# A change to a kernel

A Trainium2 kernel in raw Bass. Each change is traced through the code before it is run; then its result is given, and at the end why.

## The inputs

From the reference program:

~~~python
D_MODEL = 1024
BATCH = 1
SEQ = 1024
DEPTH = 2
CHUNK = 64
HEAD_DIM = 64
RMS_EPS = 1e-6
NEG_INF = -1e30
N_HEADS_A = (D_MODEL // 2) // HEAD_DIM
LEFT_CHUNKS_A = 8
REL_CLIP_A = 256
N_HEADS_B = (D_MODEL // 2) // HEAD_DIM
N_KV_B = max(1, N_HEADS_B // 4)
WINDOW_B = 128
BAND_B = WINDOW_B // CHUNK
T5_BUCKETS = 32
T5_MAX_DIST = 128
D_QA = N_HEADS_A * HEAD_DIM
D_QB = N_HEADS_B * HEAD_DIM
D_KVB = N_KV_B * HEAD_DIM
D_IN_AB = 3 * D_QA + D_QB + 2 * D_KVB
D_AB = D_QA + D_QB
SPLITS_AB = (D_QA, 2 * D_QA, 3 * D_QA, 3 * D_QA + D_QB, 3 * D_QA + D_QB + D_KVB)
GMLP_BLOCK = 128
C_GROUPS = 8
C_WIDTH = D_MODEL
D_FF_DENSE = ((8 * D_MODEL // 3 + 255) // 256) * 256
N_EXPERTS = 8
TOP_K = 2
D_FF_EXPERT = 7 * D_MODEL // 2
kernel_name = "hybrid_chunk_stream_encoder"
_drawn_inputs = setup_inputs
def setup_inputs(seed: int = 0) -> dict:
    key = jax.random.key(seed)
    ks = jax.random.split(key, 24)
    f32 = jnp.float32
    d = D_MODEL
    def nrm(k, shape, scale):
        return jax.random.normal(k, shape, f32) * scale
    def gain(k, n):
        return 1.0 + 0.02 * jax.random.normal(k, (n,), f32)
    return {
        "x": nrm(ks[0], (BATCH, SEQ, d), 1.0),
        "norm1_l0": gain(ks[1], d),
        "w_in_l0": nrm(ks[2], (d, D_IN_AB), d ** -0.5),
        "rel_bias_a_l0": nrm(ks[3], (N_HEADS_A, 2 * REL_CLIP_A + 1), 0.1),
        "sinks_b_l0": nrm(ks[4], (N_HEADS_B,), 0.5),
        "w_out_l0": nrm(ks[5], (D_AB, d), D_AB ** -0.5),
        "norm2_l0": gain(ks[6], d),
        "ffn_gate_l0": nrm(ks[7], (d, D_FF_DENSE), d ** -0.5),
        "ffn_up_l0": nrm(ks[8], (d, D_FF_DENSE), d ** -0.5),
        "ffn_down_l0": nrm(ks[9], (D_FF_DENSE, d), D_FF_DENSE ** -0.5),
        "norm1_l1": gain(ks[10], d),
        "w_in_l1": nrm(ks[11], (d, 2 * C_WIDTH), d ** -0.5),
        "v_norm_l1": gain(ks[12], C_WIDTH),
        "w_spatial_l1": nrm(ks[13], (C_GROUPS, GMLP_BLOCK, GMLP_BLOCK), GMLP_BLOCK ** -0.5),
        "b_spatial_l1": 1.0 + 0.1 * jax.random.normal(ks[14], (C_GROUPS, GMLP_BLOCK), f32),
        "w_out_l1": nrm(ks[15], (C_WIDTH, d), C_WIDTH ** -0.5),
        "norm2_l1": gain(ks[16], d),
        "router_l1": nrm(ks[17], (d, N_EXPERTS), d ** -0.5),
        "exp_gate_l1": nrm(ks[18], (N_EXPERTS, d, D_FF_EXPERT), d ** -0.5),
        "exp_up_l1": nrm(ks[19], (N_EXPERTS, d, D_FF_EXPERT), d ** -0.5),
        "exp_down_l1": nrm(ks[20], (N_EXPERTS, D_FF_EXPERT, d), D_FF_EXPERT ** -0.5),
        "t5_bias": nrm(ks[21], (T5_BUCKETS, N_HEADS_B), 0.1),
        "final_norm": gain(ks[22], d),
    }
def setup_inputs(seed=0):
    import zlib
    import numpy as np
    out = dict(_drawn_inputs(seed))
    spreads = {}
    factors = {'norm1_l0': 4.27,
     'rel_bias_a_l0': 2.74,
     'sinks_b_l0': 8.0,
     'v_norm_l1': 49.698,
     'final_norm': 22.537,
     'norm2_l0': 8.0,
     'norm1_l1': 4.22,
     'b_spatial_l1': 3.507,
     'norm2_l1': 16.334,
     't5_bias': 3.315}
    for name, (base, spread) in spreads.items():
        noise = np.random.default_rng([zlib.crc32(name.encode()), seed]).standard_normal(out[name].shape)
        drawn = base * np.exp(spread * noise) if base else spread * noise
        out[name] = __import__('jax').numpy.asarray(drawn.astype(out[name].dtype))
    for name, factor in factors.items():
        out[name] = (out[name] * factor).astype(out[name].dtype)
    return out
~~~

## The kernel

This version passes the check below. Parts that the changes do not touch are left out, as marked.

~~~python
from contextlib import ExitStack
import numpy as np
import concourse.bass as bass
from concourse import mybir
F32 = mybir.dt.float32
F32R = mybir.dt.float32r
U32 = mybir.dt.uint32
I32 = mybir.dt.int32
ALU = mybir.AluOpType
ACT = mybir.ActivationFunctionType
AX = mybir.AxisListType
P = 128
D = 1024
T = 1024
KD = D // P
HALF = T // 2
NT = T // P
CHUNK = 64
HD = 64
NEG = -1e30
EPS = 1e-6
LEFT_A, LEFT_B = 8, 1
TILES_A = (LEFT_A + 2) * CHUNK // P
TILES_B = 2
REL_CLIP = 256
PAIRS_A = PAIRS_B = 4
F_DENSE = 2816
F_EXP = 3584
NE = 8
NG = 8
CAP = 384
WIDTHS = (240, 256, 272, 288, 304, 336, CAP)
PIECES = -(-T // CAP)
NCAND = PIECES * NE
SLOTS = 2 * T + CAP
def t5_onehot():
    width = P + TILES_B * P - 1
    rel = TILES_B * P - 1 - np.arange(width)
    n = np.abs(rel)
    large = 8 + (np.log(np.maximum(n, 1).astype(np.float32) / np.float32(8))
                 / np.float32(np.log(128 / 8)) * np.float32(8)).astype(np.int32)
    large = np.minimum(large, 15)
    bucket = np.where(rel < 0, 16, 0) + np.where(n < 8, n, large)
    return (bucket[None, :] == np.arange(32)[:, None]).astype(np.float32)
EXT_A = P + TILES_A * P - 1
EXT_B = P + TILES_B * P - 1
def build(nc, io):
    ctx = ExitStack()
    with ctx:
        def sem(name):
            return ctx.enter_context(nc.semaphore(name))
        def sb(name, shape, dt=F32, scope=ctx):
            return scope.enter_context(nc.sbuf_tensor(name, shape, dt))
        wraw = sb("wraw", [P, 4, 1024])
        wh = sb("wh", [P, 4, 1024], F32R)
        wl = sb("wl", [P, 4, 1024], F32R)
        ident = sb("ident", [P, P])
        ones = sb("ones", [P, P])
        gains = sb("gains", [P, 4, KD])
        epsc = sb("epsc", [P, 1])
        gate = sb("gate", [P, 2, NT])
        slot = sb("slot", [P, 2, NT], U32)
        itab = sb("itab", [1, 3, NCAND + 1], I32)
        nitem = sb("nitem", [1, 1], I32)
        ps = ctx.enter_context(nc.psum_tensor("ps", [P, 8 * 512], F32))
        def bank(b, n=512, off=0):
            return ps[:, 512 * b + off:512 * b + off + n]
        scope = ExitStack()
        qh, ql, kh, kl = (sb(n, [P, T], F32R, scope) for n in ("qh", "ql", "kh", "kl"))
        vh, vl = (sb(n, [P, NT, P], F32R, scope) for n in ("vh", "vl"))
        scope.close()
        scope = ExitStack()
        hT = sb("hT", [P, KD, T], F32, scope)
        scope.close()
        scope = ExitStack()
        xg = sb("xg", [P, CAP // P, D], F32, scope)
        ybuf = sb("ybuf", [P, 4, CAP], F32, scope)
        yst = sb("yst", [P, CAP // P, 512], F32, scope)
        tokl = sb("tokl", [P, CAP // P], U32, scope)
        scope.close()
        s0 = ExitStack()
        sb("under_q", [P, 2 * T], F32, s0)
        relr = sb("relr", [8, 2 * REL_CLIP + 1], F32, s0)
        col8 = sb("col8", [8, 1], F32, s0)
        extA = sb("extA", [8, EXT_A], F32, s0)
        t5s = sb("t5s", [32, 8], F32, s0)
        onehot = sb("onehot", [32, EXT_B], F32, s0)
        extB = sb("extB", [8, EXT_B], F32, s0)
        never = sb("never", [CHUNK, 8, P], F32, s0)
        s0.close()
        vv = sb("vv", [P, NT, D])
        s1 = ExitStack()
        xh, xl = (sb(n, [P, KD, T], F32R, s1) for n in ("xh", "xl"))
        yT = sb("yT", [P, KD, T], F32, s1)
        s1a = ExitStack()
        sq = sb("sq", [P, 2, HALF], F32, s1a)
        tb = sb("tb", [P, 2, HALF], F32, s1a)
# ... lines 98 to 108 left out
        s1b.close()
        s1.close()
        s2 = ExitStack()
        st = sb("st", [P, 2, HALF], F32, s2)
        xdh, xdl = (sb(n, [P, KD, HALF], F32R, s2) for n in ("xdh", "xdl"))
        ah, al = (sb(n, [P, F_DENSE // P, HALF], F32R, s2) for n in ("ah", "al"))
        s2.close()
        s3 = ExitStack()
        sb("under_xh_xl_yT", [P, 3 * KD * T], F32, s3)
        vgain = sb("vgain", [P, D], F32, s3)
        vgh, vgl = (sb(n, [P, NT, P], F32R, s3) for n in ("vgh", "vgl"))
        ut = sb("ut", [P, T], F32, s3)
        wsh, wsl = (sb(n, [P, NG, P], F32R, s3) for n in ("wsh", "wsl"))
        bsp = sb("bsp", [P, NG, P], F32, s3)
        vstat = sb("vstat", [P, 5, NT], F32, s3)
        s3.close()
        s4 = ExitStack()
        sb("under_norm", [P, 3 * KD * T + 6 * HALF], F32, s4)
        rows = sb("rows", [P, 4, 512], F32, s4)
        rw = sb("rw", [P, KD * NE], F32, s4)
        rwh, rwl = (sb(n, [P, KD * NE], F32R, s4) for n in ("rwh", "rwl"))
        below = sb("below", [P, P], F32, s4)
        tokid = sb("tokid", [P, NT], U32, s4)
        iota8 = sb("iota8", [P, NT, NE], F32, s4)
        lg = sb("lg", [P, NT, NE], F32, s4)
        top8 = sb("top8", [P, NT, 8], F32, s4)
        topi = sb("topi", [P, NT, 8], U32, s4)
        topf = sb("topf", [P, NT, 2], F32, s4)
        pick = sb("pick", [P, 2, NT, NE], F32, s4)
        sent = sb("sent", [P, NT, NE], F32, s4)
        place0 = sb("place0", [P, 3, NE], F32, s4)
        before = sb("before", [P, NT + 1, NE], F32, s4)
        place = sb("place", [P, NT, NE], F32, s4)
        placed = sb("placed", [P, 2, NT, NE], F32, s4)
        slotf = sb("slotf", [P, 2, NT], F32, s4)
        gt = sb("gt", [P, 3, NT], F32, s4)
        zlist = sb("zlist", [P, SLOTS // P], U32, s4)
        cand = sb("cand", [1, 6, NCAND], F32, s4)
        icnt = sb("icnt", [1, NCAND + 1], F32, s4)
        eq = sb("eq", [1, NCAND + 1, NCAND], F32, s4)
        itf = sb("itf", [1, 3, NCAND + 1], F32, s4)
        s4.close()
        pk = sq[0:1].rearrange("p a c -> p (a c)")[:, 0:(NCAND + 1) * NCAND].rearrange("p (i c) -> p i c", c=NCAND)
        s5 = ExitStack()
        mst = sb("mst", [P, 2, CAP], F32, s5)
        exh, exl = (sb(n, [P, KD, CAP], F32R, s5) for n in ("exh", "exl"))
        mah, mal = (sb(n, [P, F_EXP // P, CAP], F32R, s5) for n in ("mah", "mal"))
        s5.close()
        s6 = ExitStack()
        fg = sb("fg", [P, D], F32, s6)
        y1, y2, hr, fo = (sb(n, [P, 2, D], F32, s6) for n in ("y1", "y2", "hr", "fo"))
        fstat = sb("fstat", [P, 3, NT], F32, s6)
        s6.close()
        h_d = nc.dram_tensor("h_d", [P, KD, T], F32)
        xrow_d = nc.dram_tensor("xrow_d", [T, D], F32)
        hrow_d = nc.dram_tensor("hrow_d", [T, D], F32)
        yrow_d = nc.dram_tensor("yrow_d", [SLOTS, D], F32)
        tok_d = nc.dram_tensor("tok_d", [SLOTS, 1], U32)
        extA_d = nc.dram_tensor("extA_d", [8, EXT_A], F32)
        extB_d = nc.dram_tensor("extB_d", [8, EXT_B], F32)
        tabA_d = nc.dram_tensor("tabA_d", [8, P, TILES_A * P], F32)
        tabB_d = nc.dram_tensor("tabB_d", [8, P, TILES_B * P], F32)
        raw = [sem(f"raw{j}") for j in range(4)]
        hi_done, lo_done = sem("hi_done"), sem("lo_done")
        unit_used = sem("unit_used")
        past = sem("past")
        cst = sem("cst"); setup_in = sem("setup_in"); ext_ready = sem("ext_ready")
        ext_st = sem("ext_st"); tab_ld = sem("tab_ld")
        tab_st = sem("tab_st"); t5_mm = sem("t5_mm"); gain_in = sem("gain_in")
        x_in = sem("x_in")
        n_sq, n_squ, n_rs, n_rstd = sem("n_sq"), sem("n_squ"), sem("n_rs"), sem("n_rstd")
        n_t, n_hi, n_lo = sem("n_t"), sem("n_hi"), sem("n_lo")
        bank_full, pj_hi, pj_lo = sem("bank_full"), sem("pj_hi"), sem("pj_lo")
        bias_in, sink_in, sink_cp = sem("bias_in"), sem("sink_in"), sem("sink_cp")
        sc, ttr, ex, es, st2, pn = (sem(n) for n in ("sc", "ttr", "ex", "es", "st2", "pn"))
        tr, pt_hi, pt_lo, pv, y_a, y_d = (sem(n) for n in ("tr", "pt_hi", "pt_lo", "pv", "y_a", "y_d"))
        sp_hi, sp_lo, h_in, op_mm, op_add = (sem(n) for n in ("sp_hi", "sp_lo", "h_in", "op_mm", "op_add"))
        r_in, r_hi, r_lo, lg_mm, lg_cp, r_own, rk_mm = (sem(n) for n in ("r_in", "r_hi", "r_lo", "lg_mm", "lg_cp", "r_own", "rk_mm"))
        g_exp, r_cst, slots_ok, items_ok, tok_z, tok_st = (sem(n) for n in ("g_exp", "r_cst", "slots_ok", "items_ok", "tok_z", "tok_st"))
        tr_mm, row_cp, row_st = sem("tr_mm"), sem("row_cp"), [sem(f"row_st{b}") for b in range(4)]
        list_in, x_got, xt_mm, x_hi, x_lo = (sem(n) for n in ("list_in", "x_got", "xt_mm", "x_hi", "x_lo"))
        y_cp, yt_mm, yst_cp, y_st = (sem(n) for n in ("y_cp", "yt_mm", "yst_cp", "y_st"))
        f_in, f_norm, items_done, f_add, f_sq, f_root, f_own, r_own_p = (sem(n) for n in ("f_in", "f_norm", "items_done", "f_add", "f_sq", "f_root", "f_own", "r_own_p"))
        y_z = sem("y_z")
        f_got, f_out = ([sem(f"{n}{b}") for b in range(2)] for n in ("f_got", "f_out"))
        silu_done, mul_done, act_hi, act_lo, y_add = (sem(n) for n in ("silu_done", "mul_done", "act_hi", "act_lo", "y_add"))
        ws_in, ws_masked, ws_hi, ws_lo, g_in, h_st = (sem(n) for n in ("ws_in", "ws_masked", "ws_hi", "ws_lo", "g_in", "h_st"))
        v_gelu, v_sq, v_stat, v_norm, v_hi, v_lo = (sem(n) for n in ("v_gelu", "v_sq", "v_stat", "v_norm", "v_hi", "v_lo"))
        u_gelu, sv_mm, z_add, v_root = (sem(n) for n in ("u_gelu", "sv_mm", "z_add", "v_root")); tabw = sem("tabw")
        def load_units(sp, src, q, c):
            for j in (2 * c, 2 * c + 1):
                if not (isinstance(q, int) and q == 0):
                    sp.wait_ge(lo_done, 4 * q + j - 3)
                sp.dma_start(wraw[:, j], src[:, j - 2 * c]).then_inc(raw[j], 16)
        def hi_part(act, q, j):
            act.wait_ge(raw[j], 16 * q + 16)
            if not (isinstance(q, int) and q == 0):
                act.wait_ge(unit_used, 4 * q + j - 3)
            act.activation(wh[:, j], wraw[:, j], ACT.Copy).then_inc(hi_done, 1)
        def lo_part(dve, q, j):
            dve.wait_ge(hi_done, 4 * q + j + 1)
            dve.tensor_tensor(wl[:, j], wraw[:, j], wh[:, j].bitcast(F32),
                              ALU.subtract).then_inc(lo_done, 1)
        def product(pe, out, a_hi, a_lo, b_hi, b_lo, first, last):
            pe.matmul(out, a_hi, b_hi, start=first, stop=False)
            pe.matmul(out, a_hi, b_lo, start=False, stop=False)
            return pe.matmul(out, a_lo, b_hi, start=False, stop=last)
        def wtile(w, j, k):
            return w[:, j, k * P:(k + 1) * P]
        def squares_act(act, n, src, half):
            cols = slice(half * HALF, half * HALF + HALF)
            for k in range(KD):
                if 8 * n + k - 1 > 0:
                    act.wait_ge(n_squ, 8 * n + k - 1)
                act.activation(sq[:, k % 2], src[:, k, cols], ACT.Square).then_inc(n_sq, 1)
        def sums(n):
            return bank((7, 5)[n % 2])
        def norm_act(act, n, half, dst, whole=None):
            cols = slice(half * HALF, half * HALF + HALF)
            act.wait_ge(n_squ, 8 * n + 8)
            act.activation(rs[:], sums(n), ACT.Sqrt, bias=epsc[:, 0:1], scale=1.0 / D).then_inc(n_rs, 1)
            for k in range(KD):
                act.wait_ge(n_t, 8 * n + k + 1)
                act.activation(dst(0, k), whole[:, k, cols] if whole else tb[:, k % 2], ACT.Copy).then_inc(n_hi, 1)
        def norm_dve(dve, n, src, half, g, dst, whole=None):
            cols = slice(half * HALF, half * HALF + HALF)
            dve.wait_ge(n_rs, n + 1)
            dve.reciprocal(rstd[:], rs[:]).then_inc(n_rstd, 1)
            dve.wait_ge(n_rstd, n + 1)
            def low(k):
                dve.wait_ge(n_hi, 8 * n + k + 1)
                dve.tensor_tensor(dst(1, k), whole[:, k, cols] if whole else tb[:, k % 2], dst(0, k).bitcast(F32), ALU.subtract).then_inc(n_lo, 1)
            for k in range(KD):
                if 8 * n + k - 1 > 0:
                    dve.wait_ge(n_lo, 8 * n + k - 1)
                dve.scalar_tensor_tensor(whole[:, k, cols] if whole else tb[:, k % 2], src[:, k, cols], gains[:, g, k:k + 1], rstd[:],
                                         ALU.mult, ALU.mult).then_inc(n_t, 1)
                if k >= 1:
                    low(k - 1)
            low(KD - 1)
        def norm_pe(pe, n):
            for k in range(KD):
                pe.wait_ge(n_sq, 8 * n + k + 1)
                pe.matmul(sums(n), ones[:], sq[:, k % 2], start=k == 0, stop=k == KD - 1).then_inc(n_squ, 1)
        def xdst(half):
            return lambda part, k: (xh, xl)[part][:, k, half * HALF:half * HALF + HALF]
# ... lines 255 to 275 left out
        def evac_pairs(hi, lo, b):
            if len(hi.shape) == 3:
                return [(bank(b + g).rearrange("p (a c) -> p a c", c=P), hi[:, 4 * g:4 * g + 4], lo[:, 4 * g:4 * g + 4])
                        for g in range(2)]
            return [(bank(b + g), hi[:, g * HALF:g * HALF + HALF], lo[:, g * HALF:g * HALF + HALF]) for g in range(2)]
        def evac_act(act, m, used, hi, lo, b):
            for g, (src, h_, _) in enumerate(evac_pairs(hi, lo, b)):
                if g == 0:
                    act.wait_ge(bank_full, m + 1)
                else:
                    act.wait_ge(unit_used, used)
                act.activation(h_, src, ACT.Copy).then_inc(pj_hi, 1)
        def evac_dve(dve, e, hi, lo, b):
            for g, (src, h_, l_) in enumerate(evac_pairs(hi, lo, b)):
                dve.wait_ge(pj_hi, e + g + 1)
                dve.tensor_tensor(l_, src, h_.bitcast(F32), ALU.subtract).then_inc(pj_lo, 1)
        Y_OUT = bank(7, 256, 256)
        def tiles_of(t, n):
            return min(t + 1, n)
# ... lines 295 to 313 left out
                def output_read():
                    if t >= 1:
                        pe.wait_ge(y_a, 8 * p + t)
                        pe.wait_ge(y_d, 8 * p + t)
# ... lines 318 to 386 left out
        def attend_act(act, p, n, sink):
            if sink:
                act.activation(sinkp[:], sinks[:, bass.ds(2 * (p - PAIRS_A), 2)], ACT.Copy, scale=-1.0).then_inc(sink_cp, 1)
                act.wait_ge(sink_cp, p - PAIRS_A + 1)
            def exps(t, h):
                w = tiles_of(t, n) * P
                act.wait_ge(ttr, 16 * p + 2 * t + h + 1)
                if sink:
                    act.activation(stat[:, 2, h:h + 1], sinkp[:, h:h + 1], ACT.Exp, bias=stat[:, 0, h:h + 1], scale=-1.0)
                act.activation(prob[:, t % 2, h, 0:w], prob[:, t % 2, h, 0:w], ACT.Exp, bias=stat[:, 0, h:h + 1], scale=-1.0,
                               accum_out=stat[:, 1, h:h + 1]).then_inc(ex, 1)
            exps(0, 0)
            exps(0, 1)
            for t in range(NT):
# ... lines 401 to 403 left out
                for h in range(2):
                    act.wait_ge(tr, 16 * p + 2 * t + h + 1)
                    act.activation(pth[:, h, 0:w], bank(4 + 2 * h, w), ACT.Copy).then_inc(pt_hi, 1)
                if t + 1 < NT:
                    exps(t + 1, 0)
                    exps(t + 1, 1)
                act.wait_ge(pv, 8 * p + t + 1)
                act.activation(yT[0:HD, p, t * P:t * P + P], Y_OUT[0:HD, 0:P], ACT.Copy).then_inc(y_a, 1)
        def split_act(act, n):
            if n == 0:
# ... lines 414 to 418 left out
            for k in range(KD):
                act.activation(xh[:, k], yT[:, k], ACT.Copy).then_inc(sp_hi, 1)
        def split_dve(dve, n):
            for k in range(KD):
                dve.wait_ge(sp_hi, 8 * n + k + 1)
                dve.tensor_tensor(xl[:, k], yT[:, k], xh[:, k].bitcast(F32), ALU.subtract).then_inc(sp_lo, 1)
        def out_proj_pe(pe, q0, n):
            with pe.Fori(0, 2) as i:
                proj_qk_pe(pe, i + q0, 0, 0, lambda half, k: pe.wait_ge(sp_lo, KD * n + k + 1))
                for j in range(1, 4):
                    proj_qk_pe(pe, i + q0, j, 2 * j)
                pe.wait_ge(op_add, 8 * i + (16 * n + 8))
        def out_proj_act(act, q0, n):
            with act.Fori(0, 2) as i:
                for j in range(4):
                    hi_part(act, i + (q0 + 1), j)
# ... lines 435 to 446 left out
        def units(eng, q0, phi, n, body, first=0):
            full, rest = divmod(n, 4)
            if full:
                with eng.Fori(0, full) as i:
                    for r in range(4):
                        body(i + (q0 + (phi + r) // 4), (phi + r) % 4, 4 * i + (first + r))
            for r in range(4 * full, n):
                body(q0 + (phi + r) // 4, (phi + r) % 4, first + r)
# ... lines 455 to 469 left out
        def tiles(eng, q0, phi, nf, body):
            with eng.Fori(0, nf // 2) as i:
                for r in range(4):
                    body(i + (q0 + (phi + r) // 4), (phi + r) % 4, 2 * i + r // 2)
        def gate_up_act(act, q0, phi, nf, n, a_hi, f0, buf):
            def body(q, j, f):
# ... lines 476 to 481 left out
                if up:
                    act.wait_ge(mul_done, f + f0 + 3)
                    o = a_hi[:, bass.ds(f, 1), 0:n].rearrange("p a t -> p (a t)")
                    act.activation(o, buf[:, par, 0:n], ACT.Copy).then_inc(act_hi, 1)
            tiles(act, q0, phi, nf, body)
        def gate_up_dve(dve, q0, phi, nf, n, a_hi, a_lo, f0, buf):
# ... lines 488 to 519 left out
        def feed_act(act, q0, phi, n):
            units(act, q0 + 1, phi, n, lambda q, j, u: hi_part(act, q, j))
        def feed_dve(dve, q0, phi, n):
            units(dve, q0 + 1, phi, n, lambda q, j, u: lo_part(dve, q, j))
        def feed_last_act(act, q0, phi, n):
            hi_part(act, q0 + (1 + (phi + n - 1) // 4), (phi + n - 1) % 4)
        def feed_last_dve(dve, q0, phi, n):
            lo_part(dve, q0 + (1 + (phi + n - 1) // 4), (phi + n - 1) % 4)
        def at(u):
            return divmod(u, 4)
        NF_D = F_DENSE // P
        U_DENSE = 32
        PER_DENSE = 3 * NF_D
        Q_V = (U_DENSE + 2 * PER_DENSE) // 4
        Q_U, Q_OUT1, Q_MOE = Q_V + 2, Q_V + 4, Q_V + 6
        def dense_dst(part, k):
            return (xdh, xdl)[part][:, k]
# ... lines 537 to 601 left out
        def mix_act(act):
# ... lines 603 to 608 left out
            act.wait_ge(n_lo, 48)
            act.activation(wsh[:], yT[:, 0].rearrange("p (g i) -> p g i", g=NG), ACT.Copy).then_inc(ws_hi, 1)
            act.wait_ge(h_st, 16)
            for half in range(2):
# ... lines 613 to 620 left out
            with act.Fori(0, 2) as i:
                for j in range(4):
                    if j >= 1:
                        act.wait_ge(sv_mm, 4 * i + j)
                    act.activation(vgh[:], vv[:, :, bass.ds((4 * i + j) * P, P)], ACT.Copy).then_inc(v_hi, 1)
                    hi_part(act, i + (Q_U + 1), j)
                    if j >= 1:
# ... lines 628 to 681 left out
        R_GATE, R_SENT = 6, 7 + NT
        def route_pe(pe):
            norm_pe(pe, 6)
            norm_pe(pe, 7)
            pe.wait_ge(r_lo, 1)
            for t in range(NT):
                pe.wait_ge(n_lo, 56 if t < NT // 2 else 64)
                c = slice(t * P, t * P + P)
                for k in range(KD):
                    e = slice(k * NE, k * NE + NE)
                    mm = product(pe, bank(6, NE, t * NE), xh[:, k, c], xl[:, k, c], rwh[:, e], rwl[:, e], k == 0, k == KD - 1)
            mm.then_inc(lg_mm, 1)
            for b in range(32):
                if b >= 4:
                    pe.wait_ge(row_cp, b - 3)
                src = (yT, hT)[b // 16]
                for i in range(4):
                    mm = pe.transpose(bank(b % 4, P, P * i), src[:, 4 * (b % 2) + i, b % 16 // 2 * P:b % 16 // 2 * P + P], ident[:])
                mm.then_inc(tr_mm, 1)
                if b == 8:
                    pe.wait_ge(r_own, R_SENT)
                    pe.matmul(bank(5, NT * NE), below[:], sent[:].rearrange("p t e -> p (t e)"), start=True, stop=False)
                    pe.matmul(bank(5, NT * NE), ones[:], before[:, 0:NT].rearrange("p t e -> p (t e)"), start=False, stop=True)
                    pe.matmul(bank(4, NE), ones[:], before[:, NT], start=True, stop=True).then_inc(rk_mm, 1)
        def route_act(act):
            act.wait_ge(op_add, 32)
            squares_act(act, 6, hT, 0)
            squares_act(act, 7, hT, 1)
            norm_act(act, 6, 0, xdst(0), yT)
            norm_act(act, 7, 1, xdst(1), yT)
            act.wait_ge(r_in, 16)
            act.activation(rwh[:], rw[:], ACT.Copy).then_inc(r_hi, 1)
            for b in range(32):
                t = b % 16 // 2
                act.wait_ge(tr_mm, b + 1)
                if b >= 4:
                    act.wait_ge(row_st[b % 4], 16 * (b // 4))
                act.activation(rows[:, b % 4], bank(b % 4), ACT.Copy).then_inc(row_cp, 1)
                if b == 6:
                    act.wait_ge(r_own, R_GATE)
                    act.activation(gt[:, 1], gt[:, 0], ACT.Exp).then_inc(g_exp, 1)
                act.wait_ge(row_cp, b + 1)
                act.dma_start((xrow_d, hrow_d)[b // 16][t * P:t * P + P, 512 * (b % 2):512 * (b % 2) + 512],
                              rows[:, b % 4]).then_inc(row_st[b % 4], 16)
        def route_dve(dve):
            norm_dve(dve, 6, hT, 0, 3, xdst(0), yT)
            norm_dve(dve, 7, hT, 1, 3, xdst(1), yT)
            dve.wait_ge(r_hi, 1)
            dve.tensor_tensor(rwl[:], rw[:], rwh[:].bitcast(F32), ALU.subtract).then_inc(r_lo, 1)
            n = [0]
            def own(ins):
                n[0] += 1
                ins.then_inc(r_own, 1)
                dve.wait_ge(r_own, n[0])
# ... lines 736 to 786 left out
            for r, v in enumerate((3, 4, 0)):
                own(dve.tensor_tensor(pk, eq[:], cand[:, v:v + 1].to_broadcast([1, NCAND + 1, NCAND]), ALU.mult))
                own(dve.tensor_reduce(itf[:, r], pk, AX.X, ALU.add))
            dve.tensor_copy(itab[:], itf[:]).then_inc(items_ok, 1)
        def route_pool(pool):
            pool.wait_ge(op_add, 16)
            pool.wait_ge(y_add, 16)
            pool.wait_ge(z_add, 32)
            pool.memset(below[:], 1.0).then_inc(r_own_p, 1)
            pool.memset(zlist[:], 0).then_inc(r_own_p, 1)
            pool.wait_ge(r_own_p, 2)
            pool.affine_select(out=below[:], in_=below[:], compare_op=ALU.is_gt, fill=0.0, base=0,
                               pattern=[[1, P]], channel_multiplier=-1).then_inc(r_cst, 1)
            pool.iota(iota8[:], [[0, NT], [1, NE]], base=0, channel_multiplier=0,
                      allow_small_or_imprecise_dtypes=True).then_inc(r_cst, 1)
            pool.iota(tokid[:], [[P, NT]], base=0, channel_multiplier=1).then_inc(r_cst, 1)
            pool.iota(icnt[:], [[1, NCAND + 1]], base=1, channel_multiplier=0,
                      allow_small_or_imprecise_dtypes=True).then_inc(r_cst, 1)
            pool.memset(gt[:], 0.0).then_inc(r_cst, 1)
            pool.dma_start(rw[:], io["router"]).then_inc(r_in, 16)
            pool.dma_start(tok_d[:].rearrange("(p n) a -> p (n a)", p=P), zlist[:]).then_inc(tok_z, 16)
            pool.wait_ge(tok_z, 16)
            pool.wait_ge(slots_ok, 1)
            for t in range(NT):
                for c in range(2):
                    pool.indirect_dma_start(tok_d[:], bass.IndirectOffsetOnAxis(ap=slot[:, c, t:t + 1], axis=0),
                                            tokid[:, t:t + 1], None).then_inc(tok_st, 16)
            pool.wait_ge(tok_st, 16 * 2 * NT)
            for b in range(4):
                pool.wait_ge(row_st[b], 16 * 8)
        def fetch_rows(pool, it, base):
            pool.dma_start(tokl[:], tok_d[bass.ds(base, CAP)].rearrange("(s p) a -> p (s a)", p=P),
                           allow_slow_non_contiguous=True).then_inc(list_in, 16)
            pool.wait_ge(list_in, 16 * it + 16)
            pool.sem_inc(past, 1)
            for s_ in range(CAP // P):
                pool.indirect_dma_start(xg[:, s_], None, xrow_d[:],
                                        bass.IndirectOffsetOnAxis(ap=tokl[:, s_:s_ + 1], axis=0)).then_inc(x_got, 16)
        def turn_x_pe(pe, it):
            pe.wait_ge(x_got, 48 * it + 48)
            for k in range(KD):
                if k >= 4:
                    pe.wait_ge(x_lo, 8 * it + (k - 3))
                for s_ in range(CAP // P):
                    mm = pe.transpose(bank(k % 4, P, P * s_), xg[:, s_, k * P:k * P + P], ident[:])
                mm.then_inc(xt_mm, 1)
        def turn_x_act(act, it):
            for k in range(KD):
                act.wait_ge(xt_mm, 8 * it + (k + 1))
                act.activation(exh[:, k], bank(k % 4, CAP), ACT.Copy).then_inc(x_hi, 1)
        def turn_x_dve(dve, it):
            for k in range(KD):
                dve.wait_ge(x_hi, 8 * it + (k + 1))
                dve.tensor_tensor(exl[:, k], bank(k % 4, CAP), exh[:, k].bitcast(F32), ALU.subtract).then_inc(x_lo, 1)
        NF_E = F_EXP // P
        TURNS_E = 3 * NF_E // 4
# ... lines 843 to 845 left out
        def down_e(half):
            u = 2 * NF_E + half * (NF_E // 2)
            return u // 4, u % 4
        def rows_y_pe(pe, it, half):
            pe.wait_ge(y_cp, 8 * it + (4 * half + 4))
            for s_ in range(CAP // P):
                if half == 1:
                    pe.wait_ge(yst_cp, 6 * it + (s_ + 1 + YS0))
                for d in range(4):
                    mm = pe.transpose(bank(4 + s_, P, P * d), ybuf[:, d, s_ * P:s_ * P + P], ident[:])
                mm.then_inc(yt_mm, 1)
        def item_pe(pe, it, n):
# ... lines 858 to 867 left out
            rows_y_pe(pe, it, 1)
        def rows_y_act(act, it, half, n, base):
            for s_ in range(CAP // P):
                if s_ == 0:
                    act.wait_ge(y_st, 64 * it + 32 * half + Y0)
                act.wait_ge(yt_mm, 6 * it + (3 * half + s_ + 1 + YT0))
                act.activation(yst[:, s_], bank(4 + s_), ACT.Copy).then_inc(yst_cp, 1)
            act.wait_ge(yst_cp, 6 * it + (3 * half + 3 + YS0))
            c = slice(512 * half, 512 * half + 512)
# ... lines 877 to 879 left out
            if tail:
                act.dma_start(yrow_d[bass.ds(base + 2 * P, tail), c], yst[0:tail, 2]).then_inc(y_st, 16)
        Y0 = 16
        def copy_y_act(act, it, half, n):
            act.wait_ge(unit_used, 4 * (it * TURNS_E + Q_MOE) + (2 * NF_E + (half + 1) * (NF_E // 2)))
            act.wait_ge(yt_mm, 6 * it + (3 * half + YT0))
            for d_ in range(2, 4):
                act.activation(ybuf[:, d_, 0:n], bank((4, 0)[half] + d_, n), ACT.Copy).then_inc(y_cp, 1)
        def item_act(act, it, n, base):
            q = it * TURNS_E + Q_MOE
            f0 = it * NF_E + F0
# ... lines 891 to 926 left out
        def end_pool(pool):
            pool.wait_ge(items_done, 1)
            pool.dma_start(fg[:], io["final_norm"].partition_broadcast(P)).then_inc(f_in, 16)
            for t in range(NT):
                if t >= 2:
                    pool.wait_ge(f_sq, t - 1)
                b = t % 2
                pool.dma_start(hr[:, b], hrow_d[t * P:t * P + P]).then_inc(f_got[b], 16)
                for c, y in ((0, y1), (1, y2)):
                    pool.indirect_dma_start(y[:, b], None, yrow_d[0:2 * T],
                                            bass.IndirectOffsetOnAxis(ap=slot[:, c, t:t + 1], axis=0)).then_inc(f_got[b], 16)
        def end_dve(dve):
            def finish(t):
                b = t % 2
                dve.wait_ge(f_root, t + 1)
                dve.reciprocal(fstat[:, 2, t:t + 1], fstat[:, 1, t:t + 1]).then_inc(f_own, 1)
                dve.wait_ge(f_own, t + 1)
                dve.scalar_tensor_tensor(fo[:, b], fo[:, b], fstat[:, 2, t:t + 1], fg[:], ALU.mult, ALU.mult).then_inc(f_norm, 1)
# ... lines 945 to 956 left out
        def end_act(act):
            for t in range(NT):
                act.wait_ge(f_add, 2 * t + 2)
                act.activation(hr[:, t % 2], fo[:, t % 2], ACT.Square, accum_out=fstat[:, 0, t:t + 1]).then_inc(f_sq, 1)
                act.wait_ge(f_sq, t + 1)
                act.activation(fstat[:, 1, t:t + 1], fstat[:, 0, t:t + 1], ACT.Sqrt, bias=epsc[:, 0:1],
                               scale=1.0 / D).then_inc(f_root, 1)
        def end_sync(sp):
            for t in range(NT):
                sp.wait_ge(f_norm, t + 1)
                sp.dma_start(io["out"][t * P:t * P + P], fo[:, t % 2]).then_inc(f_out[t % 2], 16)
            for b in range(2):
                sp.wait_ge(f_out[b], 16 * NT // 2)
        QB = 4
        QO = 6
        E_B, M_B = 6 * PAIRS_A, 3 * PAIRS_A
# ... lines 973 to 976 left out
        def _(sp):
            w = io["w_main"]
            def src(u):
                return w[bass.ds(u, 2)].rearrange("u p c -> p u c")
            for c in range(2):
                load_units(sp, src(2 * c), 0, c)
            with sp.Fori(1, U_DENSE // 4) as i:
                for c in range(2):
                    load_units(sp, src(4 * i + 2 * c), i, c)
            for half in range(2):
                n = PER_DENSE // 2
                q0, c0 = divmod((U_DENSE + half * PER_DENSE) // 2, 2)
                with sp.Fori(0, n // 2) as i:
                    for c in range(2):
                        load_units(sp, src(4 * i + (U_DENSE + 2 * c)), i + (q0 + (c0 + c) // 2), (c0 + c) % 2)
                r = n // 2 * 2
                load_units(sp, src(U_DENSE + 2 * r), q0 + (c0 + r) // 2, (c0 + r) % 2)
            with sp.Fori(0, Q_MOE - Q_V) as i:
                for c in range(2):
                    load_units(sp, src(4 * i + (U_DENSE + PER_DENSE + 2 * c)), i + Q_V, c)
            we = io["w_expert"]
            def src_e(e, i, c):
                return we[bass.ds(e * (3 * NF_E) + 4 * i + 2 * c, 2)].rearrange("u p c -> p u c")
            for c in range(2):
                load_units(sp, src_e(0, 0, c), Q_MOE, c)
            sp.wait_ge(items_ok, 1)
            n_items = sp.value_load(nitem[0:1, 0:1], min_val=1, max_val=NCAND)
            with sp.Fori(0, n_items) as it:
                e = sp.value_load(itab[0:1, 0, bass.ds(it, 1)], min_val=0, max_val=NE - 1)
                with sp.Fori(1, TURNS_E) as i:
                    for c in range(2):
                        load_units(sp, src_e(e, i, c), it * TURNS_E + i + Q_MOE, c)
                e1 = sp.value_load(itab[0:1, 0, bass.ds(it + 1, 1)], min_val=0, max_val=NE - 1)
                for c in range(2):
                    load_units(sp, src_e(e1, 0, c), it * TURNS_E + (TURNS_E + Q_MOE), c)
            end_sync(sp)
        @block.gpsimd
        def _(pool):
            pool.memset(ident[:], 0.0).then_inc(cst, 1)
            pool.memset(ones[:], 1.0).then_inc(cst, 1)
            pool.memset(epsc[:], EPS).then_inc(cst, 1)
            pool.wait_ge(cst, 3)
            pool.affine_select(out=ident[:], in_=ident[:], compare_op=ALU.not_equal, fill=1.0, base=0,
                               pattern=[[-1, P]], channel_multiplier=1).then_inc(cst, 1)
            pool.dma_start(gains[:], io["gains"]).then_inc(gain_in, 16)
            pool.dma_start(yT[:], io["xT"].rearrange("(k p) t -> p k t", p=P)).then_inc(x_in, 16)
            pool.dma_start(relr[:], io["rel_rev"]).then_inc(setup_in, 16)
            pool.dma_start(t5s[:], io["t5"]).then_inc(setup_in, 16)
            pool.dma_start(onehot[:], io["onehot"]).then_inc(setup_in, 16)
            pool.wait_ge(ext_ready, 4)
            pool.dma_start(extA_d[:], extA[:]).then_inc(ext_st, 16)
            pool.dma_start(extB_d[:], extB[:]).then_inc(ext_st, 16)
            pool.wait_ge(ext_st, 32)
            for tab, ext, width, n in ((tabA_d, extA_d, EXT_A, TILES_A), (tabB_d, extB_d, EXT_B, TILES_B)):
                pool.dma_start(tab[:], bass.AP(ext, P - 1, [[width, 8], [-1, P], [1, n * P]])).then_inc(tab_ld, 16)
            pool.wait_ge(tab_ld, 32)
            for tab, q0, k0, n in ((tabA_d, 0, TILES_A * P - CHUNK, CHUNK), (tabA_d, CHUNK, 0, CHUNK),
                                   (tabB_d, 0, TILES_B * P - CHUNK, CHUNK), (tabB_d, 0, 0, CHUNK), (tabB_d, CHUNK, 0, P)):
                pool.dma_start(tab[:, q0:q0 + CHUNK, k0:k0 + n].rearrange("h p m -> p h m"), never[:, :, 0:n]).then_inc(tab_st, 16)
            pool.wait_ge(tab_st, 80)
            pool.wait_ge(n_lo, 16)
            pool.dma_start(sinks[:], io["sinks"].rearrange("(a n) -> a n", a=1).partition_broadcast(P)).then_inc(sink_in, 16)
            pool.dma_start(bias[:], tabA_d[0:2].rearrange("h p m -> p h m")).then_inc(bias_in, 16)
            with pool.Fori(1, PAIRS_A) as i:
                pool.wait_ge(ttr, 16 * i)
                pool.sem_inc(past, 1)
                pool.dma_start(bias[:], tabA_d[bass.ds(2 * i, 2)].rearrange("h p m -> p h m")).then_inc(bias_in, 16)
            with pool.Fori(0, PAIRS_B) as i:
                pool.wait_ge(ttr, 16 * i + 16 * PAIRS_A)
                pool.sem_inc(past, 1)
                pool.dma_start(bias[:, :, 0:TILES_B * P],
                               tabB_d[bass.ds(2 * i, 2)].rearrange("h p m -> p h m")).then_inc(bias_in, 16)
            pool.wait_ge(pv, 64)
            pool.dma_start(hT[:], io["xT"].rearrange("(k p) t -> p k t", p=P)).then_inc(h_in, 16)
            pool.wait_ge(y_add, 16)
            pool.dma_start(h_d[:], hT[:]).then_inc(h_st, 16)
            pool.dma_start(yT[:, 0], io["w_spatial"]).then_inc(ws_in, 16)
            pool.wait_ge(n_lo, 48)
            pool.dma_start(vgain[:], io["v_norm"].partition_broadcast(P)).then_inc(g_in, 16)
            pool.dma_start(bsp[:], io["b_spatial"].partition_broadcast(P)).then_inc(g_in, 16)
            pool.wait_ge(z_add, 32)
            pool.dma_start(hT[:], h_d[:]).then_inc(h_in, 16)
            route_pool(pool)
            pool.wait_ge(items_ok, 1)
            n_items = pool.value_load(nitem[0:1, 0:1], min_val=1, max_val=NCAND)
            pool.wait_ge(tr_mm, 32)
            with pool.Fori(0, n_items) as it:
                base = pool.value_load(itab[0:1, 1, bass.ds(it, 1)], min_val=0, max_val=SLOTS - CAP)
                fetch_rows(pool, it, base)
                pool.wait_ge(xt_mm, 8 * it + 8)
                pool.sem_inc(past, 1)
            fetch_rows(pool, n_items, 0)
            pool.wait_ge(xt_mm, 8 * n_items + 8)
            pool.sem_inc(past, 1)
            end_pool(pool)
        @block.tensor
        def _(pe):
            pe.wait_ge(cst, 4)
            pe.wait_ge(setup_in, 48)
            pe.matmul(bank(6)[0:8, 0:EXT_B], t5s[:], onehot[:], start=True, stop=True).then_inc(t5_mm, 1)
            norm_pe(pe, 0)
            norm_pe(pe, 1)
            pe.wait_ge(ext_ready, 4)
            with pe.Fori(0, PAIRS_A) as i:
                proj_qk_pe(pe, i, 0, 0, lambda half, k: pe.wait_ge(n_lo, KD * half + k + 1))
                proj_qk_pe(pe, i, 1, 2)
                proj_v_pe(pe, i, 2, 4, 2)
                attend_pe(pe, i, 6 * i + 6, TILES_A)
            with pe.Fori(0, PAIRS_B // 2) as g:
                proj_qk_pe(pe, g + QB, 0, 0)
                proj_v_pe(pe, g + QB, 1, 4, 1)
                proj_qk_pe(pe, g + QB, 2, 2)
                attend_pe(pe, 2 * g + PAIRS_A, 8 * g + E_B + 6, TILES_B)
                proj_qk_pe(pe, g + QB, 3, 2)
                attend_pe(pe, 2 * g + PAIRS_A + 1, 8 * g + E_B + 8, TILES_B)
            out_proj_pe(pe, QO, 0)
            dense_pe(pe)
            mix_pe(pe)
            route_pe(pe)
            pe.wait_ge(items_ok, 1)
            n_items = pe.value_load(nitem[0:1, 0:1], min_val=1, max_val=NCAND)
            turn_x_pe(pe, 0)
            pe.wait_ge(x_lo, KD)
            with pe.Fori(0, n_items) as it:
                tokens = pe.value_load(itab[0:1, 2, bass.ds(it, 1)], min_val=0, max_val=CAP)
                by_width(pe, tokens, lambda n: item_pe(pe, it, n))
        @block.scalar
        def _(act):
            act.sem_inc(silu_done, 2)
            for j in range(4):
                hi_part(act, 0, j)
            act.wait_ge(x_in, 16)
            act.wait_ge(cst, 4)
            squares_act(act, 0, yT, 0)
            squares_act(act, 1, yT, 1)
            norm_act(act, 0, 0, xdst(0))
            norm_act(act, 1, 1, xdst(1))
            act.wait_ge(sink_in, 16)
            with act.Fori(0, PAIRS_A) as i:
                evac_act(act, 3 * i, 4 * i + 1, qh, ql, 0)
                hi_part(act, i + 1, 0)
                evac_act(act, 3 * i + 1, 4 * i + 2, kh, kl, 2)
                hi_part(act, i + 1, 1)
                evac_act(act, 3 * i + 2, 4 * i + 4, vh, vl, 4)
                hi_part(act, i + 1, 2)
                hi_part(act, i + 1, 3)
                attend_act(act, i, TILES_A, False)
            with act.Fori(0, PAIRS_B // 2) as g:
                evac_act(act, 4 * g + M_B, 4 * g + 4 * QB + 1, kh, kl, 0)
                hi_part(act, g + QB + 1, 0)
                evac_act(act, 4 * g + M_B + 1, 4 * g + 4 * QB + 2, vh, vl, 4)
                hi_part(act, g + QB + 1, 1)
                evac_act(act, 4 * g + M_B + 2, 4 * g + 4 * QB + 3, qh, ql, 2)
                hi_part(act, g + QB + 1, 2)
                attend_act(act, 2 * g + PAIRS_A, TILES_B, True)
                evac_act(act, 4 * g + M_B + 3, 4 * g + 4 * QB + 4, qh, ql, 2)
                hi_part(act, g + QB + 1, 3)
                attend_act(act, 2 * g + PAIRS_A + 1, TILES_B, True)
            split_act(act, 0)
            out_proj_act(act, QO, 0)
            dense_act(act)
            mix_act(act)
            route_act(act)
            act.wait_ge(items_ok, 1)
            n_items = act.value_load(nitem[0:1, 0:1], min_val=1, max_val=NCAND)
            act.sem_inc(y_st, Y0)
            act.sem_inc(yst_cp, YS0)
            act.wait_ge(y_z, 1)
            turn_x_act(act, 0)
            with act.Fori(0, n_items) as it:
                base = act.value_load(itab[0:1, 1, bass.ds(it, 1)], min_val=0, max_val=SLOTS - CAP)
                tokens = act.value_load(itab[0:1, 2, bass.ds(it, 1)], min_val=0, max_val=CAP)
                by_width(act, tokens, lambda n: item_act(act, it, n, base))
            act.wait_ge(y_st, 64 * n_items + Y0)
            act.sem_inc(items_done, 1)
            end_act(act)
        @block.vector
        def _(dve):
            dve.sem_inc(mul_done, 2)
            dve.sem_inc(act_lo, 2)
            dve.wait_ge(setup_in, 48)
            dve.memset(extA[:], 0.0).then_inc(tabw, 1)
            dve.memset(never[:], 8 * NEG).then_inc(ext_ready, 1)
            dve.tensor_scalar(col8[:], relr[:, 0:1], 8.0, None, ALU.mult).then_inc(tabw, 1)
            dve.wait_ge(tabw, 2)
            far = EXT_A - (P + REL_CLIP)
            dve.tensor_scalar(extA[:, 0:far], extA[:, 0:far], col8[:, 0:1], None, ALU.add).then_inc(ext_ready, 1)
            dve.tensor_scalar(extA[:, far:EXT_A], relr[:, 0:EXT_A - far], 8.0, None, ALU.mult).then_inc(ext_ready, 1)
            dve.wait_ge(t5_mm, 1)
            dve.tensor_scalar(extB[:], bank(6)[0:8, 0:EXT_B], 8.0, None, ALU.mult).then_inc(ext_ready, 1)
            for j in range(4):
                lo_part(dve, 0, j)
            dve.wait_ge(gain_in, 16)
            norm_dve(dve, 0, yT, 0, 0, xdst(0))
            norm_dve(dve, 1, yT, 1, 0, xdst(1))
            with dve.Fori(0, PAIRS_A) as i:
                evac_dve(dve, 6 * i, qh, ql, 0)
                lo_part(dve, i + 1, 0)
                evac_dve(dve, 6 * i + 2, kh, kl, 2)
                lo_part(dve, i + 1, 1)
                evac_dve(dve, 6 * i + 4, vh, vl, 4)
                lo_part(dve, i + 1, 2)
                lo_part(dve, i + 1, 3)
                attend_dve(dve, i, TILES_A, False)
            with dve.Fori(0, PAIRS_B // 2) as g:
                evac_dve(dve, 8 * g + E_B, kh, kl, 0)
                lo_part(dve, g + QB + 1, 0)
                evac_dve(dve, 8 * g + E_B + 2, vh, vl, 4)
                lo_part(dve, g + QB + 1, 1)
                evac_dve(dve, 8 * g + E_B + 4, qh, ql, 2)
                lo_part(dve, g + QB + 1, 2)
                attend_dve(dve, 2 * g + PAIRS_A, TILES_B, True)
                evac_dve(dve, 8 * g + E_B + 6, qh, ql, 2)
                lo_part(dve, g + QB + 1, 3)
                attend_dve(dve, 2 * g + PAIRS_A + 1, TILES_B, True)
            split_dve(dve, 0)
            dve.wait_ge(h_in, 16)
            out_proj_dve(dve, QO, 0)
            dense_dve(dve)
            mix_dve(dve)
            route_dve(dve)
            dve.wait_ge(items_ok, 1)
            n_items = dve.value_load(nitem[0:1, 0:1], min_val=1, max_val=NCAND)
            dve.sem_inc(yt_mm, YT0)
            dve.wait_ge(tr_mm, 32)
            dve.memset(ybuf[:], 0.0).then_inc(y_z, 1)
            dve.wait_ge(y_z, 1)
            turn_x_dve(dve, 0)
            with dve.Fori(0, n_items) as it:
                tokens = dve.value_load(itab[0:1, 2, bass.ds(it, 1)], min_val=0, max_val=CAP)
                by_width(dve, tokens, lambda n: item_dve(dve, it, n))
            end_dve(dve)
_SHAPE = (1, T, D)
def _pe_tiles(w):
    k, n = w.shape
    return w.reshape(k // P, P, n // P, P).transpose(2, 1, 0, 3).reshape(n // P, P, k)
def _row_units(w, cols):
    k, n = w.shape
    u = 1024 // cols
    return w.reshape(k // (u * P), u, P, n // cols, cols).transpose(3, 0, 2, 1, 4).reshape(-1, P, 1024)
def _expert_units(a):
    out = np.empty((NE, 3 * F_EXP // P, P, 1024), np.float32)
    for e in range(NE):
        n = 2 * F_EXP // P
        out[e, 0:n:2] = _pe_tiles(a["exp_gate_l1"][e])
        out[e, 1:n:2] = _pe_tiles(a["exp_up_l1"][e])
        out[e, n:] = _row_units(a["exp_down_l1"][e], 512)
    return out.reshape(-1, P, 1024)
# ... lines 1225 to 1253 left out
def kernel(**inputs):
# ... lines 1255 to 1258 left out
    io = {n: nc.dram_tensor("in_" + n, v.shape, mybir.dt.from_np(v.dtype), kind="ExternalInput").ap() for n, v in arrays.items()}
    io["out"] = nc.dram_tensor("out", (T, D), F32, kind="ExternalOutput").ap()
# ... lines 1261 to 1264 left out
~~~

## The check

Each version is built for the chip and then run in the instruction-level simulator with its race detector on. The run must end, and the outputs must be finite and agree with the reference within bounds. A version can fail by a data race, a semaphore race, a deadlock, NaN or inf, wrong values, a read of memory that it has not written, or a refusal by the build. The simulator fills memory that was never written with NaN and refuses most reads of bytes that still belong to an earlier tile.

## Change 1, to the kernel above

~~~diff
--- before.py
+++ after.py
@@ -32,6 +32,7 @@
 WIDTHS = (240, 256, 272, 288, 304, 336, CAP)
 PIECES = -(-T // CAP)
 NCAND = PIECES * NE
+ROWS = 8
 SLOTS = 2 * T + CAP
 def t5_onehot():
     width = P + TILES_B * P - 1
@@ -62,6 +63,7 @@
         slot = sb("slot", [P, 2, NT], U32)
         itab = sb("itab", [1, 3, NCAND + 1], I32)
         nitem = sb("nitem", [1, 1], I32)
+        tokl = sb("tokl", [P, CAP // P], U32)
         ps = ctx.enter_context(nc.psum_tensor("ps", [P, 8 * 512], F32))
         def bank(b, n=512, off=0):
             return ps[:, 512 * b + off:512 * b + off + n]
@@ -76,7 +78,6 @@
         xg = sb("xg", [P, CAP // P, D], F32, scope)
         ybuf = sb("ybuf", [P, 4, CAP], F32, scope)
         yst = sb("yst", [P, CAP // P, 512], F32, scope)
-        tokl = sb("tokl", [P, CAP // P], U32, scope)
         scope.close()
         s0 = ExitStack()
         sb("under_q", [P, 2 * T], F32, s0)
@@ -124,7 +125,6 @@
         s3.close()
         s4 = ExitStack()
         sb("under_norm", [P, 3 * KD * T + 6 * HALF], F32, s4)
-        rows = sb("rows", [P, 4, 512], F32, s4)
         rw = sb("rw", [P, KD * NE], F32, s4)
         rwh, rwl = (sb(n, [P, KD * NE], F32R, s4) for n in ("rwh", "rwl"))
         below = sb("below", [P, P], F32, s4)
@@ -149,6 +149,11 @@
         itf = sb("itf", [1, 3, NCAND + 1], F32, s4)
         s4.close()
         pk = sq[0:1].rearrange("p a c -> p (a c)")[:, 0:(NCAND + 1) * NCAND].rearrange("p (i c) -> p i c", c=NCAND)
+        s4 = ExitStack()
+        sb("under_rows", [P, KD * T + P], F32, s4)
+        rows = sb("rows", [P, ROWS, 512], F32, s4)
+        xg0 = sb("xg0", [P, CAP // P, D], F32, s4)
+        s4.close()
         s5 = ExitStack()
         mst = sb("mst", [P, 2, CAP], F32, s5)
         exh, exl = (sb(n, [P, KD, CAP], F32R, s5) for n in ("exh", "exl"))
@@ -185,7 +190,7 @@
         sp_hi, sp_lo, h_in, op_mm, op_add = (sem(n) for n in ("sp_hi", "sp_lo", "h_in", "op_mm", "op_add"))
         r_in, r_hi, r_lo, lg_mm, lg_cp, r_own, rk_mm = (sem(n) for n in ("r_in", "r_hi", "r_lo", "lg_mm", "lg_cp", "r_own", "rk_mm"))
         g_exp, r_cst, slots_ok, items_ok, tok_z, tok_st = (sem(n) for n in ("g_exp", "r_cst", "slots_ok", "items_ok", "tok_z", "tok_st"))
-        tr_mm, row_cp, row_st = sem("tr_mm"), sem("row_cp"), [sem(f"row_st{b}") for b in range(4)]
+        tr_mm, row_cp, row_st = sem("tr_mm"), sem("row_cp"), [sem(f"row_st{b}") for b in range(ROWS)]
         list_in, x_got, xt_mm, x_hi, x_lo = (sem(n) for n in ("list_in", "x_got", "xt_mm", "x_hi", "x_lo"))
         y_cp, yt_mm, yst_cp, y_st = (sem(n) for n in ("y_cp", "yt_mm", "yst_cp", "y_st"))
         f_in, f_norm, items_done, f_add, f_sq, f_root, f_own, r_own_p = (sem(n) for n in ("f_in", "f_norm", "items_done", "f_add", "f_sq", "f_root", "f_own", "r_own_p"))
@@ -714,15 +719,15 @@
             for b in range(32):
                 t = b % 16 // 2
                 act.wait_ge(tr_mm, b + 1)
-                if b >= 4:
-                    act.wait_ge(row_st[b % 4], 16 * (b // 4))
-                act.activation(rows[:, b % 4], bank(b % 4), ACT.Copy).then_inc(row_cp, 1)
+                if b >= ROWS:
+                    act.wait_ge(row_st[b % ROWS], 16 * (b // ROWS))
+                act.activation(rows[:, b % ROWS], bank(b % 4), ACT.Copy).then_inc(row_cp, 1)
                 if b == 6:
                     act.wait_ge(r_own, R_GATE)
                     act.activation(gt[:, 1], gt[:, 0], ACT.Exp).then_inc(g_exp, 1)
                 act.wait_ge(row_cp, b + 1)
                 act.dma_start((xrow_d, hrow_d)[b // 16][t * P:t * P + P, 512 * (b % 2):512 * (b % 2) + 512],
-                              rows[:, b % 4]).then_inc(row_st[b % 4], 16)
+                              rows[:, b % ROWS]).then_inc(row_st[b % ROWS], 16)
         def route_dve(dve):
             norm_dve(dve, 6, hT, 0, 3, xdst(0), yT)
             norm_dve(dve, 7, hT, 1, 3, xdst(1), yT)
@@ -812,9 +817,9 @@
                     pool.indirect_dma_start(tok_d[:], bass.IndirectOffsetOnAxis(ap=slot[:, c, t:t + 1], axis=0),
                                             tokid[:, t:t + 1], None).then_inc(tok_st, 16)
             pool.wait_ge(tok_st, 16 * 2 * NT)
-            for b in range(4):
-                pool.wait_ge(row_st[b], 16 * 8)
-        def fetch_rows(pool, it, base):
+            for b in range(ROWS):
+                pool.wait_ge(row_st[b], 16 * (16 // ROWS))
+        def fetch_rows(pool, it, base, xg):
             pool.dma_start(tokl[:], tok_d[bass.ds(base, CAP)].rearrange("(s p) a -> p (s a)", p=P),
                            allow_slow_non_contiguous=True).then_inc(list_in, 16)
             pool.wait_ge(list_in, 16 * it + 16)
@@ -822,7 +827,7 @@
             for s_ in range(CAP // P):
                 pool.indirect_dma_start(xg[:, s_], None, xrow_d[:],
                                         bass.IndirectOffsetOnAxis(ap=tokl[:, s_:s_ + 1], axis=0)).then_inc(x_got, 16)
-        def turn_x_pe(pe, it):
+        def turn_x_pe(pe, it, xg=xg):
             pe.wait_ge(x_got, 48 * it + 48)
             for k in range(KD):
                 if k >= 4:
@@ -1057,17 +1062,17 @@
             pool.wait_ge(z_add, 32)
             pool.dma_start(hT[:], h_d[:]).then_inc(h_in, 16)
             route_pool(pool)
+            fetch_rows(pool, 0, 0, xg0)
             pool.wait_ge(items_ok, 1)
             n_items = pool.value_load(nitem[0:1, 0:1], min_val=1, max_val=NCAND)
             pool.wait_ge(tr_mm, 32)
+            for b in range(ROWS):
+                pool.wait_ge(row_st[b], 16 * (32 // ROWS))
             with pool.Fori(0, n_items) as it:
-                base = pool.value_load(itab[0:1, 1, bass.ds(it, 1)], min_val=0, max_val=SLOTS - CAP)
-                fetch_rows(pool, it, base)
+                base = pool.value_load(itab[0:1, 1, bass.ds(it + 1, 1)], min_val=0, max_val=SLOTS - CAP)
                 pool.wait_ge(xt_mm, 8 * it + 8)
                 pool.sem_inc(past, 1)
-            fetch_rows(pool, n_items, 0)
-            pool.wait_ge(xt_mm, 8 * n_items + 8)
-            pool.sem_inc(past, 1)
+                fetch_rows(pool, it + 1, base, xg)
             end_pool(pool)
         @block.tensor
         def _(pe):
@@ -1095,7 +1100,8 @@
             route_pe(pe)
             pe.wait_ge(items_ok, 1)
             n_items = pe.value_load(nitem[0:1, 0:1], min_val=1, max_val=NCAND)
-            turn_x_pe(pe, 0)
+            pe.wait_ge(row_cp, 32)
+            turn_x_pe(pe, 0, xg0)
             pe.wait_ge(x_lo, KD)
             with pe.Fori(0, n_items) as it:
                 tokens = pe.value_load(itab[0:1, 2, bass.ds(it, 1)], min_val=0, max_val=CAP)
@@ -1143,6 +1149,8 @@
             act.sem_inc(yst_cp, YS0)
             act.wait_ge(y_z, 1)
             turn_x_act(act, 0)
+            for b in range(ROWS):
+                act.wait_ge(row_st[b], 16 * (32 // ROWS))
             with act.Fori(0, n_items) as it:
                 base = act.value_load(itab[0:1, 1, bass.ds(it, 1)], min_val=0, max_val=SLOTS - CAP)
                 tokens = act.value_load(itab[0:1, 2, bass.ds(it, 1)], min_val=0, max_val=CAP)
~~~

### Trace

1. The diff, hunk by hunk.
 - `ROWS = 8`. `tokl` (12 bytes) moves from the `xg` scope to a permanent place before `ps`.
 - `rows` leaves the old `s4`, so `rw` to `itf` slide down 8192 bytes. A second `s4` puts `rows` (8 slots) and `xg0` behind `under_rows`.
 - `row_st` grows from four to eight semaphores. `route_act` indexes by `b % ROWS`.
 - `route_pool` waits for 16*(16//8)=32 per slot instead of 128. `fetch_rows` and `turn_x_pe` take the `xg` buffer.
 - Pool fetches item 0 into `xg0` before `items_ok`, then waits `row_st` 64. Its loop fetches `it + 1` after `xt_mm`, and the trailing fetch and wait go.
 - PE gains `row_cp` 32. ACT gains eight `row_st` waits of 64.

2. Layout. `vv` and the `hT`/`xg` scopes share a base B0, and `s1` starts at B1 = B0+32768. Offsets from B1: `xh` 0-32768, `xl` 32768-65536, `yT` 65536-98304, norm temporaries to 110592. `under_rows` is 33280 bytes, so `rows` is 33280-49664 and `xg0` 49664-61952, both inside `xl`. In `s5`, `mst` is 0-3072, `exh` to 15360, `exl` to 27648, `mah` to 70656, `mal` to 113664. So `rows` and `xg0` also lie under `mah`, and not under `exh` or `exl`.

3. Space. Permanent tensors are 49152+1024+128 plus small ones, about 50848 with 32-byte rounding; `vv` brings B1 to about 83616. `s3` ends at B1+126976+160, about 210752, against about 208 KiB. The growth is one small tensor. The hidden attention scope cannot be summed, but it too grows only by that much. The four extra semaphores leave the printed count near 114 of the 256 on the core, of which some are reserved.

4. Does the first `rows` write hit `xl` while it is still read? The last `xl` reads are the router products ending in `lg_mm`. The transposes follow on PE, and ACT waits `tr_mm >= 1`. The Trainium skill (TensorE) states that matmuls complete in program order, so the router products are over. PE had waited `n_lo` 64, which covers the DVE writes of `xl`. Closed.

5. Slot reuse. b=0..7: no wait. b=8: `row_st[0] >= 16`. b=16: `row_st[0] >= 32`. b=31: `row_st[7] >= 48`. Each slot receives 4 DMAs, final value 64. Each later DMA on a slot is issued only after the earlier ones' full count, so increments of two transfers never mix. Pool's 32 can only mean blocks b and b+8, which together are exactly the 16 `xrow_d` blocks. PSUM banks remain `b % 4`, guarded by `row_cp` b-3.

6. First fetch. `fetch_rows(pool, 0, 0, xg0)` comes after `tok_st` 256 and the `row_st` waits of 32, so both `tok_d` and `xrow_d` are complete. `list_in` 16 guards `tokl`. `slots_ok` (DVE, after logits) puts the `xg0` write after `xl` use. Is base 0 right for item 0? The lines that fill `cand` are left out. The slot space is compact (`SLOTS = 2 * T + CAP`), and the first nonempty expert starts at slot 0 if items go in candidate order; nothing printed contradicts it.

7. PE turn of item 0. It overwrites banks 0-3, which ACT reads for blocks 28-31. Formerly the full `row_st` wait behind `x_got` covered this; now `pe.wait_ge(row_cp, 32)` does. ACT and DVE write `exh`/`exl` in the old `xh`, whose last reads precede `lg_mm`. Row DMAs may still be in flight, but `rows` starts at 33280, above 27648.

8. Does `mah` overwrite `rows` or `xg0` early? Printed `gate_up_act` writes `a_hi` on ACT. ACT waits all eight `row_st` at 64 before its item loop, so row DMAs have finished reading. ACT's own `turn_x_act(act, 0)` waited `xt_mm` 8, so PE has read `xg0`. Closed on both.

9. The slid tables. `rw` 110592, `rwh`/`rwl` to 111360, `below` to 111872, `tokid` to 111904, then `iota8` through `pick` to 113504, `sent` to 113760. These now lie under `mal` 26 and 27. `tokid`'s scatter ends at `tok_st`, ahead of `x_got`, which PE and hence DVE's item work follow. `below` and `sent` are read by PE before `rk_mm`, ahead of item work on PE; the others end in routing. `gate` and `slot` are permanent.

10. The other neighbour: `ut` at 110592-114688 and `wsh` at 114688-118784 now lie under these tables (`zlist` near 115072). Could Pool's memsets precede the last `ut` read? They wait `z_add` 32. `mix_dve` is left out; eight blocks with four increments each suit an add and a multiply for two halves, and `wsh` is read by the products feeding those. The old placement also depended on `z_add` 32 for `wsl` and `bsp`. No printed line shows a later `ut` read.

11. Pool loop. it=0: `xt_mm` 8, so `xg0` and `tokl` are done with; `fetch_rows(1)` waits `list_in` 32 and raises `x_got` to 96, which PE's turn of item 1 needs (48*1+48). `xg` sits on `hT`: Pool waited `tr_mm` 32, so all `hT` transposes are over. it=1: `xt_mm` 16, so `xg` is free. Last it=n-1: fetch n, at table index n at most 24 of 25 entries. Its base is bounds-checked and its data is only the surplus prefetch; any list entry is initialised by `zlist` or the scatter. The number of fetches stays n+1.

12. Does the loop deadlock? Pool's fetch 0 needs blocks 0-15 stored; those need PE and ACT, plus DVE's `r_own` counts: the gate at b=6 and `R_SENT` at b=8. The rank product is at b=8, before PE's new waits. Fetch it+1 needs only turn it. No cycle.

13. Removed final wait `xt_mm` 8n+8. `end_pool` now waits `items_done`, which ACT raises after its last turn copies and stores. The last `exl` writes could touch `y2`/`hr`, yet the removed wait covered only `x_lo` 8n+4, so it was never what ordered the rest; `y_cp` and `yt_mm` lead from DVE through PE to ACT's stores, though DVE's item order is partly left out. `hrow_d` is ready by Pool's `row_st` 64.

14. Weighing: no fault found in the printed lines. The riskiest new access is `mah` over `rows` and `xg0`, closed by ACT's `row_st` 64 waits and `turn_x_act`'s `xt_mm` waits. What remains uncertain is the hidden `z_add` count for `ut` and item 0's base. The forecast is a pass.

Verdict before the run: it passes the check (chance of passing: 86 in 100).

### Result

The version passed the check.

## Why change 1 passed

A near version failed with a data race:

~~~text
PsumBankConflict: PSUM bank conflict (core 0): PE WRITE(ps) and the earlier Activation READ(ps) both use PSUM bank 0, partitions 0-31, and nothing orders them: the earlier instruction is Activation instruction #961 and engine PE is only synchronized with Activation instructions through #959.
Prior Instruction I-12769 : ACT Activation wait:S[row_st4]>=48 out=[dt.float32@rows_set+2048:[[4096, 128], [1, 512]]] in=[dt.float32@ps_set:[[4096, 128], [1, 512]], 0, 1, 0] func=ActivationFunctionType.Copy  update:S[row_cp]++1
[cut]
~~~

From that version to this one:

~~~diff
--- before.py
+++ after.py
@@ -1101,4 +1101,5 @@
             pe.wait_ge(items_ok, 1)
             n_items = pe.value_load(nitem[0:1, 0:1], min_val=1, max_val=NCAND)
+            pe.wait_ge(row_cp, 32)
             turn_x_pe(pe, 0, xg0)
             pe.wait_ge(x_lo, KD)
~~~

The place that broke in the near version was PE's first `turn_x_pe`, whose transposes overwrite PSUM banks 0 to 3 while ACT may still be copying blocks 28 to 31 out of them. In `route_pe` the last guard, at b=31, is `pe.wait_ge(row_cp, b - 3)`, that is 28, so only blocks 0 to 27 are known to be copied.

In the old kernel Pool waited `16 * 8` on all four `row_st` before `fetch_rows`, so `x_got` carried PE past all 32 copies. The change lowers this to `16 * (16 // ROWS)`, 32 on each of eight semaphores: blocks 0 to 15 only. `x_got` then no longer protects the copies of blocks 28 to 31 out of banks 0 to 3. The later waits for 64, on Pool and ACT, do not precede PE's first turn.

`pe.wait_ge(row_cp, 32)` closes it. The near version lacked that line alone, and its message names PE writing bank 0 against an ACT copy that waits `S[row_st4]>=48` and writes `rows_set+2048`: slot 4, third reuse, which is b=28, the first uncovered block. The deciding rule, that two engines on one bank and quadrant need an ordering, is in the message and in the Trainium skill's PSUM page.

On a chip. No chip run of this version is shown, and a pass in the simulator leaves that open.

The trace in hindsight. The forecast was right. Step 7 decided it: it named banks 0-3 with blocks 28-31, the `row_st` wait that covered them before, and `row_cp` 32 now; the near version's message confirms that pairing for bank 0 and block 28. The recounted offsets, the 114 semaphores and the counts 32, 64 and 96 agree with the code.

Steps 6, 10 and 13 leaned on left-out lines: the base of item 0, the meaning of `z_add` 32, and the item order on DVE and ACT. The pass settles these for the simulated input; other routings were not run.

To carry over. When a prefetch is moved ahead of a full wait, list every engine that relied on that wait through the prefetch's semaphore. Here PE's reuse of PSUM banks needed its own count of ACT's last four copies.
